# A change to a kernel

A Trainium2 kernel in Tile. Each change is traced through the code before it is run; then its result is given, and at the end why.

## The inputs

From the reference program:

~~~python
D_MODEL = 1024
BATCH = 1
SEQ = 256
DEPTH = 2
GRID_W = 64
CTX_LEN = 256
NORM_EPS = 1e-6
RW_HEAD_DIM = 64
RW_DIM = D_MODEL // 2
RW_HEADS = RW_DIM // RW_HEAD_DIM
RW_LORA_W = 32
RW_LORA_A = 32
RW_LORA_G = 96
RW_GN_EPS = 64e-5
RW_COLS = 3 * RW_DIM + 2 * RW_LORA_W + 2 * RW_LORA_A + RW_LORA_G
RW_SPLITS = (RW_DIM, 2 * RW_DIM, 3 * RW_DIM, 3 * RW_DIM + 2 * RW_LORA_W, 3 * RW_DIM + 2 * RW_LORA_W + 2 * RW_LORA_A)
MB_HEAD_DIM = 64
MB_DIM = D_MODEL // 2
MB_HEADS = MB_DIM // MB_HEAD_DIM
MB_GROUPS = 2
MB_STATE = 128
MB_CONV = 5
MB_CHUNK = 128
MB_XBC = MB_DIM + 2 * MB_GROUPS * MB_STATE
MB_COLS = MB_DIM + MB_XBC + 2 * MB_HEADS
MB_SPLITS = (MB_DIM, MB_DIM + MB_XBC)
MIX_IN = RW_COLS + MB_COLS
MIX_OUT = RW_DIM + MB_DIM
NA_HEAD_DIM = 64
NA_HEADS = D_MODEL // NA_HEAD_DIM
NA_KH = 8
NA_KW = 16
NA_QB = 16
NA_KB = 32
D_FF = 2816
N_EXPERTS = 8
TOP_K = 2
kernel_name = 'hybrid_rwkv7_mamba2_natten_moe_dit'
~~~

The reference program's inputs, by name, type and shape:

~~~text
x: float32 [1, 256, 1024]
c: float32 [1, 1024]
ctx: float32 [1, 256, 1024]
c_ctx: float32 [1024]
w_ada: float32 [2, 1024, 6144]
b_ada: float32 [2, 6144]
norm_mix: float32 [2, 1024]
norm_ffn: float32 [2, 1024]
norm_final: float32 [1024]
mix_w_in: float32 [1, 1024, 3312]
mix_w_out: float32 [1, 1024, 1024]
rw_mu: float32 [1, 2, 1760]
rw_w0: float32 [1, 2, 512]
rw_w_up: float32 [1, 2, 32, 512]
rw_a0: float32 [1, 2, 512]
rw_a_up: float32 [1, 2, 32, 512]
rw_g_up: float32 [1, 96, 512]
rw_k_k: float32 [1, 512]
rw_k_a: float32 [1, 512]
rw_r_k: float32 [1, 2, 8, 64]
rw_gn_w: float32 [1, 512]
rw_gn_b: float32 [1, 512]
mb_conv_w: float32 [1, 5, 1024]
mb_conv_b: float32 [1, 1024]
mb_dt_bias: float32 [1, 2, 8]
mb_a_log: float32 [1, 2, 8]
mb_d: float32 [1, 8]
mb_norm_w: float32 [1, 512]
ffn_w1: float32 [1, 1024, 2816]
ffn_w3: float32 [1, 1024, 2816]
ffn_w2: float32 [1, 2816, 1024]
na_w_qkv: float32 [1, 1024, 3072]
na_w_out: float32 [1, 1024, 1024]
na_rpb: float32 [1, 16, 15, 31]
moe_router_w: float32 [1, 1024, 8]
moe_router_b: float32 [1, 8]
moe_w1: float32 [1, 8, 1024, 2816]
moe_w3: float32 [1, 8, 1024, 2816]
moe_w2: float32 [1, 8, 2816, 1024]
~~~

## The kernel

This version passes the check below. Parts that the changes do not touch are left out, as marked.

~~~python
from contextlib import ExitStack
import concourse.bass as bass
import concourse.tile as tile
from concourse import mybir
from concourse._compat import with_exitstack
from concourse.masks import make_identity
F32 = mybir.dt.float32
F32R = mybir.dt.float32r
I32 = mybir.dt.int32
AF = mybir.ActivationFunctionType
OP = mybir.AluOpType
AX = mybir.AxisListType
PSUM = bass.MemoryType.PSUM
D = 1024
KO = 8
NT = 512
FF = 2816
# ... lines 18 to 21 left out
def hybrid_kernel(ctx, tc, a, out):
    nc = tc.nc
    V, S, G, T, SY = nc.vector, nc.scalar, nc.gpsimd, nc.tensor, nc.sync
# ... lines 25 to 82 left out
    Z_COLS = 3312
    zplan = [("dt", 3296, 16), ("B", 2784, 256), ("C", 3040, 256), ("x", 2272, 256), ("x", 2528, 256),
# ... lines 85 to 87 left out
    KS = range(KO)
    ada = {(0, 0): ada_chunks(0, 0)}
    ZM = 7
    zm_ch = [col_chunks(a["mix_w_in"], 0, Z_COLS, c0, w, KS) for _, c0, w in zplan[:ZM]]
# ... lines 92 to 99 left out
    for seg in range(2):
# ... lines 101 to 104 left out
        for ft in (range(0, 6), range(6, 12), range(12, 18), range(18, 22)):
            up = [[col_chunks(a[n], 0, FF, 128 * f, 256, KS) for n in ("ffn_w1", "ffn_w3")] for f in ft[::2]]
# ... lines 107 to 113 left out
    FB = [(f, min(512, FF - f)) for f in range(0, FF, 512)]
    moe_ch = []
    for e in range(NE):
        up = []
# ... lines 118 to 135 left out
    za = pool(zas, "za", "right")
    zcs = ctx.enter_context(ExitStack())
    zc = pool(zcs, "zc", "right")
# ... lines 139 to 146 left out
    def bank(tag="a"):
        turn[0] += 1
        tag = tag.split()[turn[0] % len(tag.split())]
        return pp.tile([128, 512], F32, name=tag, tag=tag, bufs=BANKS[tag])
    ident = cst.tile([128, 128], F32, name="ident")
# ... lines 152 to 164 left out
    for seg in range(2):
        xts.append(s0.tile([128, 2, D], F32, name=f"xt{seg}"))
# ... lines 167 to 169 left out
    def rows(name, ap, n, width=128, split=None):
# ... lines 171 to 174 left out
        t, at = groups[-1]
        dst = t[at:at + n, 0:width]
        if split:
            dst = dst.rearrange("p (a b) -> p a b", b=split)
# ... lines 179 to 210 left out
    for seg in range(2):
# ... lines 212 to 221 left out
        for k in range(0, KO, 2):
# ... lines 223 to 226 left out
            dst = xn[seg][:, k:k + 2, :].rearrange("p k t -> p (k t)")
# ... lines 228 to 237 left out
    G.iota(s8, pattern=[[128, 4], [1, 128]], base=0, channel_multiplier=-64, allow_small_or_imprecise_dtypes=True)
    V.tensor_scalar(sel8, s8, 0.0, None, op0=OP.is_ge)
    V.tensor_scalar(s8, s8, 64.0, None, op0=OP.is_lt)
# ... lines 241 to 251 left out
    mods = [cst.tile([128, 48, 2], F32, name=f"mod{l}") for l in range(2)]
    def ada_part(l, q):
        p = bank()
        for ko in range(KO):
            for h in range(2):
                w = get_raw(ada[l, q][ko][h])
                for x in range(2):
                    j = 2 * h + x
                    T.matmul(p[32 * j:32 * j + 32, :], cpad[:, ko, :], w[:, 512 * x:512 * x + 512], start=ko == 0,
                             stop=ko == KO - 1, skip_group_check=True)
# ... lines 262 to 264 left out
        pick = ident.rearrange("p (j n) -> p j n", n=32)[:, :, 0:2]
        for b in range(4):
            T.matmul(p2[:, 8 * b:8 * b + 8], m[:, 128 * b:128 * b + 128], pick, start=True, stop=True)
        dst = mods[l][:, 16 * q:16 * q + 16, :].rearrange("p (j b) r -> p j b r", b=4)
        src = p2[:, 0:32].rearrange("p (b j r) -> p j b r", j=4, r=2)
        bias = pv(f"ba{l}", 16 * q, 16).rearrange("p (j b) -> p j b", b=4)
        for r in range(2):
            V.tensor_tensor(dst[:, :, :, r], src[:, :, :, r], bias, OP.add)
    def scale_cols(l, which, name):
        g = cst.tile([128, KO, 2], F32, name=f"g{l}{which}")
        V.scalar_tensor_tensor(g, mods[l][:, which * 8:which * 8 + 8, :], 1.0,
                               pv(name, 0, 8)[:, :, None].to_broadcast([128, KO, 2]), OP.add, OP.mult)
        return g
    MOD = (1, 0)
    def finish_rstd(pool_, st, n, mul, add):
        k = st.shape[1]
        r = pool_.tile([128, 4, 8], F32, name="rstd", tag="rstd", bufs=2)[:, :k, :n]
        V.tensor_scalar(r, st, mul, add, op0=OP.mult, op1=OP.add)
# ... lines 283 to 285 left out
    def rows_of(r, o, tag="a"):
        _, k, n = r.shape
        p = bank(tag)
        for t in range(k):
            T.transpose(p[0:n, 128 * t:128 * t + 128], r[:, t, :], ident)
        V.tensor_copy(o[0:n, 0:128 * k], p[0:n, 0:128 * k])
        return o
    def norm_mod(h, m, g, shift, hi, lo, pool_, o=0, tag="a", eng=None):
        st = bank(tag)
        step = KO if eng else 2
        for k0 in range(0, KO, step):
# ... lines 297 to 302 left out
            for j in range(2):
                for t in range(2):
                    T.matmul(st[:, t:t + 1], sq[:, j, 128 * t:128 * t + 128], ones[:, 0:1], start=k0 + j + t == 0,
                             stop=k0 + step + j == KO + 1 and t == 1, skip_group_check=True)
        r = finish_rstd(pool_, st[:, 0:2].rearrange("p (t n) -> p t n", n=1), 1, 1.0 / D, EPS)
# ... lines 308 to 310 left out
        for ko in range(KO):
# ... lines 312 to 315 left out
            S.activation(x, t, AF.Identity, bias=b)
            if lo is not None:
                V.scalar_tensor_tensor(lo[:, ko, o:o + 256], t, b, x.bitcast(F32), OP.add, OP.subtract)
    def split(hi, lo, src, eng="v"):
        if eng == "v":
            V.tensor_copy(hi, src)
        else:
            S.activation(hi, src, AF.Copy)
        V.tensor_tensor(lo, src, hi.bitcast(F32), OP.subtract)
    def split_ws(i, eng=None):
# ... lines 326 to 332 left out
        for k0 in range(0, n, step):
            m = min(step, n - k0)
            ks = slice(k0 // w0, (k0 + m) // w0)
            x = w[:, ks]
            hi, lo = (wpool[0].tile([128, size], F32R, name=x, tag=x, bufs=nsplit[0])[:, :m] for x in ("whi", "wlo"))
            if len(shape) == 2:
                hi, lo = (y.rearrange("p (k m) -> p k m", m=w0) for y in (hi, lo))
            if i in pool_hi:
                G.tensor_copy(hi, x)
            else:
                S.activation(hi, x, AF.Copy)
            on_pool = 0 <= i - mo_first and (lambda n, k: n<30 and n%3==0)(i - mo_first, k0 // step)
            (G if on_pool else eng or V).tensor_tensor(lo, x, hi.bitcast(F32), OP.subtract)
            out_.append((ks, hi, lo))
# ... lines 347 to 381 stand in the diff
    zg = [zo[seg].tile([96, 256], F32, name=f"zg{seg}") for seg in range(2)]
    sz = zo2.tile([128, 4, NT], F32, name="sz")
    xm = zo2.tile([128, 4, NT], F32, name="xm")
    Bm = zo2.tile([128, 2, NT], F32, name="Bm")
    Cm = zo2.tile([128, 2, NT], F32, name="Cm")
    zdt = zo2.tile([16, NT], F32, name="zdt")
    def segs(x):
        return x.rearrange("p (s t) -> p s t", s=2)
    def shift(d, z, mt, m):
        q = slice(0, m)
        z = z[q]
        S.activation(d, z, AF.Identity, scale=c0v[q, mt:mt + 1])
        V.scalar_tensor_tensor(d[:, 1:], z[:, :255], pv("mup", mt, 1, q), d[:, 1:], OP.mult, OP.add)
        V.scalar_tensor_tensor(d[:, :255], z[:, 1:], pv("mun", mt, 1, q), d[:, :255], OP.mult, OP.add)
    def conv(dst, p, ct):
        S.activation(dst, p, AF.Identity, scale=cwh[:, 16 + ct:17 + ct], bias=cbh[:, ct:ct + 1])
        d, z = segs(dst), segs(p)
# ... lines 399 to 403 left out
        silu2(dst, dst)
    def silu2(dst, half):
        t = zc.tile([128, NT], F32, name="th", tag="th", bufs=2)
        S.activation(t, half, AF.Tanh)
        V.scalar_tensor_tensor(dst, t, 1.0, half, OP.add, OP.mult)
# ... lines 409 to 412 left out
    def z_use(kind, c0, w):
        def use(m, p):
            m0 = 128 * m
            ft = (c0 + m0) // 128
            if kind == "lora":
                for seg in range(2):
                    shift((zg if m else zl)[seg], p[:, 256 * seg:256 * seg + 256], 12 + m, min(w - m0, 128))
            elif kind in "rkv":
                dst = {"r": rT, "k": kT, "v": vT}[kind]
                for seg in range(2):
                    shift(dst[seg][:, ft % 4, :], p[:, 256 * seg:256 * seg + 256], ft, 128)
            elif kind == "dt":
                S.activation(zdt, p[0:16], AF.Copy)
            elif kind == "g":
                half = zc.tile([128, NT], F32, name="gh", tag="th", bufs=2)
                S.activation(half, p, AF.Copy, scale=0.5)
                silu2(sz[:, (c0 + m0 - 1760) // 128, :], half)
            else:
                ct = (c0 + m0 - 2272) // 128
                conv(xm[:, ct, :] if ct < 4 else (Bm[:, ct - 4, :] if ct < 6 else Cm[:, ct - 6, :]), p, ct)
        return use
# ... lines 434 to 436 left out
    for h in range(2):
        G.iota(io[64 * h:64 * h + 64, :, 0:64], pattern=[[0, 2], [1, 64]], base=0, channel_multiplier=-1,
               allow_small_or_imprecise_dtypes=True)
    sgn = c0.tile([128, 1], F32, name="sgn")
    V.memset(sgn[0:64], -0.5)
    V.memset(sgn[64:128], 1.0)
    V.tensor_scalar(mk[:, 0, :], io[:, 0, 0:64], 0.0, sgn, op0=OP.is_ge, op1=OP.mult)
    V.tensor_scalar(mk[:, 1, :], io[:, 1, 0:64], 0.0, sgn, op0=OP.is_gt, op1=OP.mult)
    mkf = mk.rearrange("p a t -> p (a t)")
    tri = []
    for d in range(2):
        io1 = io
        t1 = c0.tile([128, 2, 65], F32, name=f"tri{d}")
        base, cm = ((0, 1), (127, -1))[d]
        G.iota(io1, pattern=[[-64, 2], [-1, 65]], base=base, channel_multiplier=cm, allow_small_or_imprecise_dtypes=True)
        V.tensor_scalar(t1, io1, 0.0, DECAY, op0=OP.is_lt, op1=OP.mult)
        G.iota(io2, pattern=[[-64, 2], [0, 65]], base=base - 32, channel_multiplier=cm, allow_small_or_imprecise_dtypes=True)
        V.tensor_scalar(io2, io2, 0.0, DECAY, op0=OP.is_lt, op1=OP.mult)
# ... lines 455 to 461 stand in the diff
    S.dma_start(up[0:64, :], a["rw_w_up"][0].rearrange("d l c -> (d l) c"))
    S.dma_start(up[64:128, :], a["rw_a_up"][0].rearrange("d l c -> (d l) c"))
    gup = mkp.tile([96, 512], F32, name="gup")
    S.dma_start(gup, a["rw_g_up"][0])
    mbs = ctx.enter_context(ExitStack())
    mb = pool(mbs, "mb", "right")
    def bt(shape, name, tag=None, bufs=1):
        return mb.tile(shape, F32, name=name, tag=tag or name, bufs=bufs)
    tm2 = []
    df = bt([128, 128], "df")
    G.iota(df, pattern=[[1, 128]], base=0, channel_multiplier=-1, allow_small_or_imprecise_dtypes=True)
    for d in range(2):
        m = bt([128, 128], f"tmk{d}")
        V.tensor_scalar(m, df, 0.0, None, op0=(OP.is_ge, OP.is_le)[d])
        tm2.append(m)
# ... lines 477 to 483 left out
    for j in range(4):
        T.transpose(p[:, 16 * j:16 * j + 16], zdt[:, 128 * j:128 * j + 128], ident[0:16, 0:16])
    x = bt([128, 4, 16], "dx")
    V.tensor_tensor(x, p[:, 0:64].rearrange("p (j n) -> p j n", n=16), dtb[:, None, :].to_broadcast([128, 4, 16]), OP.add)
    u = bt([128, 4, 16], "du")
    V.scalar_tensor_tensor(u, x, -1.0, x, OP.mult, OP.max)
    S.activation(u, u, AF.Exp, scale=-1.0)
    w = bt([128, 4, 16], "dw")
    V.tensor_scalar(w, u, 2.0, None, op0=OP.add)
# ... lines 493 to 500 left out
    V.tensor_scalar(x, x, 0.0, None, op0=OP.max)
# ... lines 502 to 504 left out
    V.tensor_tensor(Ad, dts, ang[:, None, :].to_broadcast([128, 4, 16]), OP.mult)
# ... lines 506 to 514 left out
    V.tensor_tensor(dec, tot, cs, OP.subtract)
# ... lines 516 to 519 left out
    for j in range(4):
        T.transpose(p[0:16, 128 * j:128 * j + 128], cs[:, j, :], ident)
    csr = bt([16, NT], "csr", "cb", bufs=2)
    V.tensor_copy(csr, p[0:16])
    G.dma_start(cscr, csr)
    order = ([0, 1, 2, 3], [1, 0, 3, 2])
    for g_ in range(2):
        hq = slice(4 * g_, 4 * g_ + 4)
        Btk = bt([128, 4, 128], "Btk")
        p = bank("b")
        for j in range(4):
            T.transpose(p[:, 128 * j:128 * j + 128], Bm[:, g_, 128 * j:128 * j + 128], ident)
        S.activation(Btk, p.rearrange("p (j n) -> p j n", j=4), AF.Copy)
# ... lines 533 to 535 left out
        for jj in range(2):
            p = bank("b")
            for k in range(2):
                for h in range(2):
                    T.transpose(p[:, 256 * k + 128 * h:256 * k + 128 * h + 128],
                                xm[:, 2 * g_ + h, 256 * jj + 128 * k:256 * jj + 128 * k + 128], ident)
            for k in range(2):
                j = 2 * jj + k
                for d in range(2):
                    V.tensor_tensor(Xd[d][:, j], p[:, 256 * k:256 * k + 256].rearrange("p (h f) -> p h f", f=64),
                                    dts[:, j, 8 * d + 4 * g_:8 * d + 4 * g_ + 4, None].to_broadcast([128, 4, 64]), OP.mult)
        for i in range(3):
            for d in range(2):
                j = order[d][i]
                n_ = slice(8 * d + 4 * g_, 8 * d + 4 * g_ + 4)
                xd = bt([128, 4, 64], "xdd", bufs=2)
                G.tensor_tensor(xd, Xd[d][:, j], dec[:, j, n_, None].to_broadcast([128, 4, 64]), OP.mult)
# ... lines 553 to 557 left out
                else:
                    G.tensor_tensor(Sst[d][i], Sst[d][i - 1], etot[:, j, n_, None].to_broadcast([128, 4, 64]), OP.mult)
# ... lines 560 to 563 left out
        for j in range(4):
            js = slice(128 * j, 128 * j + 128)
            T.matmul(p[:, js], Bm[:, g_, js], Cm[:, g_, js], start=True, stop=True)
        for d in range(2):
            V.tensor_tensor(Gm[d], p.rearrange("p (j t) -> p j t", j=4), tm2[d][:, None, :].to_broadcast([128, 4, 128]),
                            OP.mult)
        for hp in (2 * g_, 2 * g_ + 1):
            Yp = bank("ch")
            for d in range(2):
                LE = []
                for p_ in range(2):
                    n = 8 * d + 2 * hp + p_
                    cb = bt([128, NT], "cb", bufs=2)
                    G.dma_start(cb, dram_row(cscr, n))
                    ec = bt([128, NT], "ec", bufs=3)
                    S.activation(ec, cb, AF.Exp)
                    lt = bt([128, 4, 128], "lt", bufs=4)
                    for j in range(4):
                        V.tensor_scalar(lt[:, j, :], cb[:, 128 * j:128 * j + 128], cs[:, j, n:n + 1], 0.0,
                                        op0=OP.subtract, op1=OP.min)
                    S.activation(lt, lt, AF.Exp)
                    V.tensor_tensor(lt, lt, Gm[d], OP.mult)
                    G.tensor_tensor(ec, ec, Cm[:, g_, :], OP.mult)
                    LE.append((lt, ec))
                for j in range(4):
                    js = slice(128 * j, 128 * j + 128)
                    for p_, (lt, ec) in enumerate(LE):
                        T.matmul(Yp[64 * p_:64 * p_ + 64, js], Xd[d][:, j, 2 * hp + p_ - 4 * g_, :], lt[:, j, :],
                                 start=d + j == 0, stop=False, skip_group_check=True)
                    if (d, j) in Sin:
                        for p_, (lt, ec) in enumerate(LE):
                            T.matmul(Yp[64 * p_:64 * p_ + 64, js], Sin[d, j][:, 2 * hp + p_ - 4 * g_, :], ec[:, js],
                                     start=False, stop=d == 1 and j == 3, skip_group_check=True)
            for seg in range(2):
                y = moS[seg][:, 4 + hp, :]
                tk = slice(256 * seg, 256 * seg + 256)
                V.scalar_tensor_tensor(y, xm[:, hp, tk], mbd[:, hp:hp + 1], Yp[:, tk], OP.mult, OP.add)
                V.tensor_tensor(y, y, sz[:, hp, tk], OP.mult)
        st = bank("b")
        for h in range(2):
            sq = bt([128, NT], "sqm", "cb", bufs=2)
            for seg in range(2):
                S.activation(sq[:, 256 * seg:256 * seg + 256], moS[seg][:, 4 + 2 * g_ + h, :], AF.Square)
            for j in range(4):
                T.matmul(st[:, j:j + 1], sq[:, 128 * j:128 * j + 128], ones[:, 0:1],
                         start=h == 0 and j == 0, stop=h == 1 and j == 3, skip_group_check=True)
        r = finish_rstd(mb, st[:, 0:4].rearrange("p (j n) -> p j n", n=1), 1, 1.0 / 256, EPS)
        rt = rows_of(r, bt([1, NT], "rowst", "lt", bufs=4), "b")
        p = bank("b")
        T.matmul(p, ones[0:1, :], rt[0:1, :], start=True, stop=True)
        for hp in (2 * g_, 2 * g_ + 1):
            for seg in range(2):
                y = moS[seg][:, 4 + hp, :]
                V.scalar_tensor_tensor(y, y, pv("mnw", hp), p[:, 256 * seg:256 * seg + 256], OP.mult, OP.mult)
    mbs.close()
    zs2.close()
    def key_norms(seg):
        st = bank("y")
        for hp in range(4):
            sq = c0.tile([128, 256], F32, name="sqk", tag="scr", bufs=1)
            S.activation(sq, kT[seg][:, hp, :], AF.Square, scale=pv("kk", hp))
            for t in range(2):
                T.matmul(st[:, 8 * t + 2 * hp:8 * t + 2 * hp + 2], sq[:, 128 * t:128 * t + 128], blk[:, ::64],
                         start=hp == 0 and t == 0, stop=hp == 3 and t == 1, skip_group_check=True)
        r = mkp.tile([128, 2, 8], F32, name="rk8")
        S.activation(r, st[:, 0:16].rearrange("p (t n) -> p t n", t=2), AF.Sqrt)
        V.tensor_scalar(r, r, 1e-12, None, op0=OP.max)
        V.reciprocal(r, r)
# ... lines 632 to 638 stand in the diff
            for seg in range(2):
                S.activation(zl[seg][0:64, :], zl[seg][0:64, :], AF.Tanh)
                S.activation(zg[seg], zg[seg], AF.Tanh, scale=0.5)
                G.tensor_scalar(zg[seg], zg[seg], 0.5, 0.5, op0=OP.mult, op1=OP.add)
    zcs.close()
    zas.close()
    mxs = ctx.enter_context(ExitStack())
    mxp = [pool(mxs, "mx0")]
    NB = [4, 2]
    TG = {"yrw": "ic", "sqf": "sg", "rh": "kd", "tm": "w0p", "rb": "sg", "Xu": "Xu", "Au": "Au", "X0": "Au"}
    def mt(shape, name, tag=None, bufs=1):
        return mxp[0].tile(shape, F32, name=name, tag=tag or TG.get(name, name), bufs=bufs)
    a0h = c0.tile([128, 8], F32, name="a0h")
    V.tensor_scalar(a0h, pv("a0", 0, 8), 0.5, None, op0=OP.mult)
    kah = c0.tile([128, 4], F32, name="kah")
# ... lines 654 to 662 stand in the diff
        return x.rearrange("p (c t) -> p c t", t=64)
    RB = "b"
    def prepare(seg, hp, krow, parts):
        AAm, bonus, g, e0 = parts
        i = hp % 2
        bonus, g, e0 = bonus[:, i], g[:, i], e0[:, i]
        r_, k_, v_, zl_ = rT[seg][:, hp, :], kT[seg][:, hp, :], vT[seg][:, hp, :], zl[seg]
        f0 = 128 * hp
        AR = mt([128, 2, 4, 128], "AR", bufs=NB[0])
        w0p = mt([128, 2, 128], "w0p")
        G.dma_start(w0p, dram(a["rw_w0"], f0, [[0, 128], [512, 2], [1, 128]]))
        vr = mt([128, 256], "vr", bufs=2)
        S.activation(vr, v_[:, ::-1], AF.Copy)
        kk = mt([128, 256], "kk")
        p = bank(RB)
# ... lines 678 to 699 stand in the diff
        V.scalar_tensor_tensor(ic, ic, 1.0, kk[:, None, :].to_broadcast([128, 2, 256]), OP.add, OP.mult)
        EE = mt([128, 2, 2, 4, 65], "EE")
        for d in range(2):
            p = bank(RB)
            for t in range(2):
                T.matmul(p[:, 130 * t:130 * t + 130], sg[:, d, 1 - t if d else t, :], tri[d], start=True, stop=True)
            for s_ in range(2):
                S.activation(EE[:, s_, d].rearrange("p c t -> p (c t)"), p[:, 0:260], AF.Exp, scale=(1.0, -1.0)[s_])
        Ep, En = EE[:, 0], EE[:, 1]
        V.tensor_tensor(g[:, :, 0:3], Ep[:, :, 0:3, 64], En[:, :, 1:4, 0], OP.mult)
        V.tensor_copy(g[:, :, 3], Ep[:, :, 3, 64])
        V.tensor_copy(e0, En[:, :, 0, 0])
        BK = mt([128, 2, 4, 128], "BK")
        BG = mt([128, 2, 4, 128], "BG", bufs=2)
        for d in range(2):
            V.tensor_tensor(BK[:, d, :, 0:64], timed(ic[:, d], d), En[:, d, :, 1:65], OP.mult)
            V.tensor_tensor(BK[:, d, :, 64:128], timed(kd[:, d], d), En[:, d, :, 1:65], OP.mult)
            V.tensor_tensor(AR[:, d, :, 64:128], timed(kk, d), Ep[:, d, :, 0:64], OP.mult)
            V.tensor_tensor(AR[:, d, :, 0:64], timed(r_, d), Ep[:, d, :, 1:65], OP.mult)
            G.tensor_tensor(BG[:, d], BK[:, d], g[:, d, :, None].to_broadcast([128, 4, 128]), OP.mult)
            ps = [bank("ch b") for p_ in range(2)]
            for c in range(4):
                for p_ in range(2):
                    q = slice(64 * p_, 64 * p_ + 64)
                    T.matmul(ps[p_][:, 128 * c:128 * c + 128], BK[q, d, c, :], AR[q, d, c, :], start=True, stop=True)
            for p_ in range(2):
                u = 16 * i + 8 * d + 4 * p_
                V.tensor_tensor(AAm[:, u:u + 4, :], ps[p_].rearrange("p (c x) -> p c x", c=4),
                                mkf[:, None, :].to_broadcast([128, 4, 128]), OP.mult)
        V.tensor_tensor(kd, kd, r_[:, None, :].to_broadcast([128, 2, 256]), OP.mult)
        rb = mt([128, 2, 128], "rb")
        for d in range(2):
            G.tensor_scalar(rb[:, d, :], blk, pv("rk", 4 * d + hp), None, op0=OP.mult)
        p = bank(RB)
        for d in range(2):
# ... lines 735 to 740 stand in the diff
        i = hp % 2
        for d in range(2):
            p = bank(tag)
            for c in range(4):
                T.transpose(p[:, 128 * c:128 * c + 128], BG[:, d, c, :], ident)
            S.activation(TB[:, 8 * d:8 * d + 8, :].rearrange("q (p c) f -> q c p f", c=4),
                         p.rearrange("q (c p f) -> q c p f", c=4, p=2), AF.Copy, scale=sgn)
# ... lines 748 to 756 stand in the diff
        for h, AA in enumerate(AAs):
            for i in range(2):
                o = 64 * h + 32 * i
                V.transpose(out=Au[o:o + 32], in_=AA[32 * i:32 * i + 32, :, 64 + 32 * i:96 + 32 * i].rearrange("p u t -> p t u"))
        Xu = mt([n_, 32, 32], "Xu")
        G.memset(Xu, 0.0)
        G.memset(Xu.rearrange("p t s -> p (t s)")[:, ::33], 1.0)
        for s in range(31):
            n, m = 31 - s, s + 1
            tm = mt([n_, 256], "tm")[:, :n * m].rearrange("p (a b) -> p a b", b=m)
            V.tensor_tensor(tm, Au[:, s + 1:, s:s + 1].to_broadcast([n_, n, m]),
                            Xu[:, s:s + 1, 0:m].to_broadcast([n_, n, m]), OP.mult)
            V.tensor_tensor(Xu[:, s + 1:, 0:m], Xu[:, s + 1:, 0:m], tm, OP.add)
        return Xu
    def unpack(AA, Xu, h):
        X0 = mt([64, 32, 32], "X0")
        o = 64 * h
        V.transpose(out=X0[0:32].rearrange("p u s -> p s u"), in_=Xu[o:o + 32].rearrange("u t s -> u s t"))
        for i in range(2):
            q = slice(32 * i, 32 * i + 32)
# ... lines 777 to 794 stand in the diff
        ws = [(i, d, p_) for i in range(2) for d in range(2) for p_ in range(2)]
        first = seg == 0 and c == 0
# ... lines 797 to 836 stand in the diff
            x = AAm[:, 4 * w + c, 0:64]
            T.matmul(Y[q, n0:n0 + 64], TA[:, 4 * w + c, :], x[:, ::-1] if d else x, start=p_ not in ystart,
                     stop=False, skip_group_check=True)
            ystart.add(p_)
        if not first:
            for k in range(4):
# ... lines 843 to 850 stand in the diff
        yf = y.rearrange("p i t -> p (i t)")
        S.activation(yf, Y, AF.Copy)
        p = bank(FB)
        T.matmul(p, blk, yf, start=True, stop=True)
        V.scalar_tensor_tensor(yf, p, -1.0 / 64, yf, OP.mult, OP.add)
        sq = mt([128, 512], "sqf", "Au" if own else None)
        S.activation(sq, yf, AF.Square)
        st = bank(FB)
        for t in range(4):
            T.matmul(st[:, 2 * t:2 * t + 2], sq[:, 128 * t:128 * t + 128], blk[:, ::64], start=t == 0, stop=t == 3,
                     skip_group_check=True)
        r = finish_rstd(mxp[0], st[:, 0:8].rearrange("p (t n) -> p t n", t=4), 2, 1.0 / 64, 64e-5)
        rt = rows_of(r, mt([2, 512], "rowst", "Au" if own else TG.get("sqf", "sqf")), FB)
        p = bank(FB)
        T.matmul(p, sel8[0:2, 0, :], rt, start=True, stop=True)
        V.tensor_tensor(yf, yf, p, OP.mult)
        for i in range(2):
            hp = 2 * h2 + i
            V.tensor_scalar(y[:, i], y[:, i], pv("gnw", hp), pv("gnb", hp), op0=OP.mult, op1=OP.add)
        V.tensor_tensor(y, y, bonus, OP.add)
        p = bank(FB)
        for i in range(2):
            hp = 2 * h2 + i
            T.matmul(p[:, 256 * i:256 * i + 256], gup[:, 128 * hp:128 * hp + 128], zg[seg], start=True, stop=True)
        V.tensor_tensor(moS[seg][:, 2 * h2:2 * h2 + 2, :], y, p.rearrange("p (i t) -> p i t", i=2), OP.mult)
    def mixer(seg):
        for group in ([(0, 1)], [(0,), (1,)])[seg]:
            st = {}
            for h2 in group:
                tag = "b" if len(group) > 1 and h2 else "ch"
                parts = (mt([128, 32, 128], "AA", bufs=NB[1]), moS[seg][:, 2 * h2:2 * h2 + 2, :],
                         mt([128, 2, 2, 4], "gdec", bufs=2), mt([128, 2, 2], "e0", bufs=2))
                pre = [prepare(seg, 2 * h2 + i, krow[seg], parts) for i in range(2)]
                st[h2] = [parts, pre, tag]
                if len(group) == 1:
                    Xu = invert([parts[0]])
                TA = mt([128, 32, 64], "TA", bufs=len(group))
                TB = [mt([128, 16, 64], "TB", ("EE", "BK")[i] if tag == "b" else f"TB{i}") for i in range(2)]
                for i in range(2):
                    operands(seg, 2 * h2 + i, (TA, TB), tag, *pre[i][1:])
                st[h2].append((TA, TB))
            if len(group) > 1:
                Xu = invert([st[h2][0][0] for h2 in group])
            for h, h2 in enumerate(group):
                AA = st[h2][0][0]
                merge(AA, unpack(AA, Xu, h), st[h2][2])
                st[h2].append((bank(("y", "b")[h]), set()))
            for c in range(4):
                for h2 in group:
                    (AA, bonus, g, e0), pre, tag, (TA, TB), (Y, ystart) = st[h2]
                    chain(seg, h2, c, (AA, TA, TB, g, e0), [x[0] for x in pre], Y, ystart, tag)
            for h, h2 in enumerate(group):
                finish(seg, h2, st[h2][4][0], st[h2][0][1], ("y", "b")[h])
    mixer(0)
    for l, q in ((0, 1), (0, 2), (1, 0), (1, 1), (1, 2)):
        ada_part(l, q)
    mxs.close()
    z0s.close()
    mxp[0] = pool(mxs, "mx1")
    NB[:] = 2, 1
    TG.clear()
    TG.update(Xu="EE", Au="BK", X0="BK")
    mixer(1)
    hcs = ctx.enter_context(ExitStack())
    hcp = pool(hcs, "hcp", "right")
    fs = ctx.enter_context(ExitStack())
    fp = pool(fs, "fp", "right")
    g0f = scale_cols(0, 4, "nf0")
    def ft_(shape, name, dt=F32, bufs=1, tag=None):
        return fp.tile(shape, dt, name=name, tag=tag or name, bufs=bufs)
    def residual(l, which, seg):
        def use(ft, p):
            h = hS[seg][:, ft, :]
            V.scalar_tensor_tensor(h, p, mods[l][:, 8 * which + ft, MOD[seg]:MOD[seg] + 1], h, OP.mult, OP.add)
        return use
    def load_h(seg, xt):
        hS[seg] = (hcp, res)[seg].tile([128, KO, 256], F32, name="h", tag=("hc", "h8")[seg])
        for t in range(2):
            G.dma_start(xt[t], a[("ctx", "x")[seg]][0, 128 * t:128 * t + 128, :])
        for k in range(0, KO, 2):
            p = bank()
            for j in range(2):
                for t in range(2):
                    T.transpose(p[:, 256 * j + 128 * t:256 * j + 128 * t + 128], xt[t][:, 128 * (k + j):128 * (k + j) + 128], ident)
            S.activation(hS[seg][:, k:k + 2, :].rearrange("p k t -> p (k t)"), p, AF.Copy)
    def mix_ffn(seg, fill=None):
        x = ft_([128, KO, 256], "xH", F32R), ft_([128, KO, 256], "xL", F32R), TOK
        for k in range(0, KO, 4):
            split(x[0][:, k:k + 4, :], x[1][:, k:k + 4, :], moS[seg][:, k:k + 4, :], "s")
        for i, chs in enumerate(mo_ch[seg]):
            project(chs, [x], lambda m, p: residual(0, 2, seg)(2 * i + m, p))
        x = ft_([128, KO, 256], "xH", F32R), ft_([128, KO, 256], "xL", F32R), TOK
        norm_mod(hS[seg], MOD[seg], g0f, mods[0][:, 24:32, :], x[0], x[1], fp, eng=(None, G)[seg])
        if fill:
            fill()
        for fr, up_, dn in f_ch[seg]:
            gg = ft_([128, 6, 256], "gH", F32R), ft_([128, 6, 256], "gL", F32R), TOK
            for i, (c1, c3) in enumerate(up_):
                s_ = ft_([128, 2, 256], "su", bufs=2)
                def gate(m, p):
                    if seg:
                        S.activation(s_[:, m], p, AF.Silu)
                    else:
                        S.activation(s_[:, m], p, AF.Tanh, scale=0.5)
                        V.scalar_tensor_tensor(s_[:, m], s_[:, m], 1.0, p, OP.add, OP.mult)
                def prod(m, p):
                    V.scalar_tensor_tensor(s_[:, m], s_[:, m], (0.5, 1.0)[seg], p, OP.mult, OP.mult)
                    if m:
                        split(gg[0][:, 2 * i:2 * i + 2, :], gg[1][:, 2 * i:2 * i + 2, :], s_, "s")
                project(c1, [x], gate)
                project(c3, [x], prod)
            for i, chs in enumerate(dn):
                project(chs, [gg], lambda m, p: residual(0, 5, seg)(2 * i + m, p))
# ... lines 964 to 972 left out
    G.iota(sl, pattern=[[1, 128]], base=1, channel_multiplier=0, allow_small_or_imprecise_dtypes=True)
# ... lines 974 to 981 left out
    nt([128, 256 + 2048], "bias", "xH0")
# ... lines 983 to 986 left out
    for n in range(3):
        nt([128, NT], "P", bufs=3)
# ... lines 989 to 992 left out
    norm_mod(hS[0], MOD[0], g1m, mods[1][:, 0:8, :], *xs1[0], npool, tag="ch", eng=G)
    def values_of(seg, xs, tag, gs=range(4)):
        xH, xL = xs
        for i in gs:
            chs = v_ch[seg][i]
            p = bank(tag)
            for k0, ci in chs:
                for ks, wh, wl in split_ws(ci):
                    for t in range(2):
                        ts_, os_ = slice(128 * t, 128 * t + 128), slice(256 * t, 256 * t + 256)
                        for k in range(ks.stop - ks.start):
                            ko = k0 + ks.start + k
                            for x, w in ((xH, wh), (xH, wl), (xL, wh)):
                                T.matmul(p[:, os_], x[:, ko, ts_], w[:, k, :], start=ko + t == 0 and x is xH and w is wh,
                                         stop=ko == KO - 1 and t == 1 and x is xL, skip_group_check=True)
            last = S.activation(v1[:, 2 * seg:2 * seg + 2, 256 * i:256 * i + 256], p.rearrange("p (t m) -> p t m", t=2), AF.Copy)
# ... lines 1009 to 1023 left out
    G.iota(ic1, pattern=[[1, 64]], base=0, channel_multiplier=0, allow_small_or_imprecise_dtypes=True)
# ... lines 1025 to 1028 left out
    V.tensor_scalar(ic1, ic1, 16.0, None, op0=OP.is_lt)
# ... lines 1030 to 1043 left out
    def use_k(seg):
        def use(ft, p):
            for j, q in enumerate(HALF):
                k = kS[ft][:, j, 256 * seg:256 * seg + 256]
                S.activation(k[q], p[q], AF.Copy)
                V.tensor_tensor(k[HALF[1 - j]], p[q], k[q].bitcast(F32), OP.subtract)
# ... lines 1050 to 1058 left out
    for seg in range(2):
        xH, xL = xs1[seg]
        for i, chs in enumerate(k_ch[seg]):
            project(chs, [(xH, xL, TOK)], lambda m, p: use_k(seg)(2 * i + m, p), tag="a b")
        if seg:
            for i, chs in enumerate(q_ch):
                project(chs, [(xH, xL, TOK)], lambda m, p: use_q(2 * i + m, p), tag="a b")
            last = qlast[0]
# ... lines 1067 to 1071 left out
    G.iota(ej, pattern=[[1, 8], [-1, 8]], base=0, channel_multiplier=0, allow_small_or_imprecise_dtypes=True)
    V.tensor_scalar(ej, ej, 0.0, None, op0=OP.is_gt)
    G.iota(ut, pattern=[[1, 128]], base=0, channel_multiplier=-1, allow_small_or_imprecise_dtypes=True)
    V.tensor_scalar(ut, ut, 0.0, None, op0=OP.is_gt)
# ... lines 1076 to 1079 left out
    for ko in range(KO):
# ... lines 1081 to 1084 left out
    bias = nt([128, 256 + 2048], "bias", "xH0")
# ... lines 1086 to 1090 left out
    def scores(n):
        hp, p_, qt = n // 4, n // 2 % 2, n % 2
# ... lines 1093 to 1106 left out
        S.activation(P, p, AF.Exp, scale=-1.0, bias=sm[:, 0:1], accum_out=sm[:, 1:2])
# ... lines 1108 to 1145 left out
    hl = hS[1]
# ... lines 1147 to 1165 left out
    for i, chs in enumerate(no_ch):
# ... lines 1167 to 1189 left out
    for t in range(2):
        ps = [bank("a"), bank("a")]
        for ko in range(KO):
# ... lines 1193 to 1210 left out
    last = V.tensor_scalar(asg, asg, 2.0, None, op0=OP.is_lt)
# ... lines 1212 to 1227 left out
    def gathered(es, ps_, tag="a", mid=None):
        for i, e in enumerate(es):
            for t in range(2):
                last = V.tensor_scalar(oh[:, t, 128 * i:128 * i + 128], sl, ps_[:, t, e:e + 1], None, op0=OP.is_equal)
# ... lines 1232 to 1263 left out
    def scatter(ps, scg, ns_=range(2)):
# ... lines 1265 to 1288 left out
        for _ in range(KO):
# ... lines 1290 to 1298 left out
    def final_norm():
        for t in range(2):
# ... lines 1301 to 1305 left out
            xs = et([128, 22, 128], "xo", ("gH", "gL")[t])
# ... lines 1307 to 1314 left out
    for e in range(NE):
        up, dn = moe_ch[e]
# ... lines 1317 to 1319 left out
        for (f, w), groups_ in zip(FB, up):
            ps = [bank("b"), bank("b")]
# ... lines 1322 to 1329 left out
            s_ = et([128, 512], "su", bufs=2)
# ... lines 1331 to 1337 left out
            src = p[:, 0:w].rearrange("p (k t) -> p k t", k=nb)
# ... lines 1339 to 1369 left out
        ps = [bank("ch"), bank("ch")]
        for h, chs in enumerate(dn):
# ... lines 1372 to 1384 left out
    with tc.If(rv > 128):
        for e in range(NE):
# ... lines 1387 to 1393 left out
            for f, w in FB:
                ps = [bank("b"), bank("b")]
# ... lines 1396 to 1403 left out
                s_ = et([128, 512], "su", bufs=2)
# ... lines 1405 to 1411 left out
            ps = [bank("ch"), bank("ch")]
# ... lines 1413 to 1442 left out
~~~

## The check

Each version is built for the chip and then run in the instruction-level simulator with its race detector on. The run must end, and the outputs must be finite and agree with the reference within bounds. A version can fail by a data race, a semaphore race, a deadlock, NaN or inf, wrong values, a read of memory that it has not written, or a refusal by the build. The simulator fills memory that was never written with NaN and refuses most reads of bytes that still belong to an earlier tile. Tile gives a tile its slot at its first write; tiles of one tag take their slots in the order in which the code first writes them, while other ready work may be reordered; a deadlock over slots is found when the kernel is built.

## Change 1, to the kernel above

~~~diff
--- before.py
+++ after.py
@@ -347,35 +347,38 @@
         return out_
     def project(chs, xs, use, w=256, tag="a"):
         ms = [(m0, min(w, m0 + 128)) for m0 in range(0, w, 128)]
-        bs = [bank(tag) for _ in ms] if len(xs) == 2 else [bank(tag)]
+        x = xs[0]
+        n = x[2].stop - x[2].start
+        per = 512 // n
+        bs = [bank(tag) for _ in ms[::per]]
         k00 = chs[0][0]
         kn = chs[-1][0] + stream[chs[-1][1]][1][0] - k00
         begun = set()
         for k0, ci in chs:
             for ks, wh, wl in split_ws(ci):
                 for i, (m0, m1) in enumerate(ms):
+                    bi, o = i // per, n * (i % per)
                     for k in range(ks.stop - ks.start):
                         kx = k0 + ks.start + k - k00
                         for w_, part in ((wh, 0), (wh, 1), (wl, 0)):
-                            for j, x in enumerate(xs):
-                                bi, o = (i, 256 * j) if len(xs) == 2 else (0, 256 * i)
-                                last = kx == kn - 1 and w_ is wl and (j == 1 if len(xs) == 2 else i == len(ms) - 1)
-                                T.matmul(bs[bi][0:m1 - m0, o:o + 256], w_[:, k, m0:m1], x[part][:, kx, x[2]],
-                                         start=bi not in begun, stop=last, skip_group_check=True)
-                                begun.add(bi)
+                            last = kx == kn - 1 and w_ is wl and (i % per == per - 1 or i == len(ms) - 1)
+                            T.matmul(bs[bi][0:m1 - m0, o:o + n], w_[:, k, m0:m1], x[part][:, kx, x[2]],
+                                     start=bi not in begun, stop=last, skip_group_check=True)
+                            begun.add(bi)
         for i in range(len(ms)):
-            use(i, bs[i] if len(xs) == 2 else bs[0][:, 256 * i:256 * i + 256])
+            use(i, bs[i // per][:, n * (i % per):n * (i % per) + n])
     ada_part(0, 0)
     g0m = scale_cols(0, 1, "nm0")
     TOK = slice(0, 256)
-    aS = [[p_.tile([128, KO, 256], F32R, name=f"a{n}{seg}") for n in "hl"] + [TOK] for seg, p_ in enumerate((zc, za))]
+    aS = [p_.tile([128, KO, NT], F32R, name=f"a{n}") for n, p_ in (("h", zc), ("l", za))] + [slice(0, NT)]
     for ko in range(KO):
         for seg in range(2):
             m = MOD[seg]
             t = xn[seg][:, ko, :]
-            S.activation(aS[seg][0][:, ko, :], t, AF.Identity, scale=g0m[:, ko, m:m + 1], bias=mods[0][:, ko, m:m + 1])
+            ah, al = (x[:, ko, 256 * seg:256 * seg + 256] for x in aS[:2])
+            S.activation(ah, t, AF.Identity, scale=g0m[:, ko, m:m + 1], bias=mods[0][:, ko, m:m + 1])
             V.tensor_scalar(t, t, g0m[:, ko, m:m + 1], mods[0][:, ko, m:m + 1], op0=OP.mult, op1=OP.add)
-            (V, G)[seg].tensor_tensor(aS[seg][1][:, ko, :], t, aS[seg][0][:, ko, :].bitcast(F32), OP.subtract)
+            (V, G)[seg].tensor_tensor(al, t, ah.bitcast(F32), OP.subtract)
     s0s.close()
     rT, kT, vT = [[zo[seg].tile([128, 4, 256], F32, name=f"{n}T{seg}") for seg in range(2)] for n in "rkv"]
     zl = [zo[seg].tile([128, 256], F32, name=f"zl{seg}") for seg in range(2)]
@@ -455,7 +458,7 @@
         V.tensor_tensor(t1, t1, io2, OP.subtract)
         tri.append(t1.rearrange("p a t -> p (a t)"))
     for i in range(ZM):
-        project(zm_ch[i], aS, z_use(*zplan[i]), w=zplan[i][2], tag="a a y")
+        project(zm_ch[i], [aS], z_use(*zplan[i]), w=zplan[i][2], tag="a a y")
     mks = ctx.enter_context(ExitStack())
     mkp = pool(mks, "mkp")
     up = mkp.tile([128, 512], F32, name="up")
@@ -632,7 +635,7 @@
         return rows_of(r, mkp.tile([8, 256], F32, name=f"krow{seg}"), "y")
     krow = []
     for chs, z in zip(zr_ch, zplan[ZM:]):
-        project(chs, aS, z_use(*z), w=z[2], tag="a a y")
+        project(chs, [aS], z_use(*z), w=z[2], tag="a a y")
         if z[:2] == ("v",1280):
             krow += [key_norms(seg) for seg in range(2)]
         if z[0] == "lora":
@@ -654,9 +657,7 @@
     V.tensor_scalar(kah, pv("ka", 0, 4), 0.5, None, op0=OP.mult)
     omk = c0.tile([128, 4], F32, name="omk")
     V.tensor_scalar(omk, kah, -1.0, 1.0, op0=OP.mult, op1=OP.add)
-    Sb = [mkp.tile([128, 8, 128], F32, name=f"Sb{i}") for i in range(2)]
-    for s_ in Sb:
-        G.memset(s_, 0.0)
+    Sb = [mkp.tile([128, 8, 64], F32, name=f"Sb{i}") for i in range(2)]
     def timed(x, d):
         if d:
             x = x[:, ::-1]
@@ -678,22 +679,22 @@
         T.matmul(p[:, 0:256], sel8[:, hp, :], krow, start=True, stop=True)
         V.scalar_tensor_tensor(kk, k_, pv("kk", hp), p[:, 0:256], OP.mult, OP.mult)
         sg = mt([128, 2, 2, 128], "sg")
+        ic = mt([128, 2, 256], "ic")
+        ps = [bank(RB) for d in range(2)]
+        for t in range(2):
+            for d in range(2):
+                q = slice(32 * d, 32 * d + 32)
+                T.matmul(ps[d][:, 128 * t:128 * t + 128], zl_[q, 128 * t:128 * t + 128], up[q, f0:f0 + 128], start=True, stop=True)
+        pi = [bank("ch b") for d in range(2)]
         for d in range(2):
-            p = bank(RB)
-            for t in range(2):
-                T.matmul(p[:, 128 * t:128 * t + 128], zl_[32 * d:32 * d + 32, 128 * t:128 * t + 128],
-                         up[32 * d:32 * d + 32, f0:f0 + 128], start=True, stop=True)
-            V.tensor_tensor(sg[:, d], p[:, 0:256].rearrange("p (t f) -> p t f", t=2),
+            q = slice(64 + 32 * d, 96 + 32 * d)
+            T.matmul(pi[d][:, 0:256], up[q, f0:f0 + 128], zl_[q, :], start=True, stop=True)
+        for d in range(2):
+            V.tensor_tensor(sg[:, d], ps[d][:, 0:256].rearrange("p (t f) -> p t f", t=2),
                             w0p[:, d:d + 1, :].to_broadcast([128, 2, 128]), OP.add)
+            S.activation(ic[:, d, :], pi[d][:, 0:256], AF.Tanh, scale=0.5, bias=a0h[:, 4 * d + hp:4 * d + hp + 1])
         S.activation(sg, sg, AF.Tanh, scale=0.5)
         V.tensor_scalar(sg, sg, 0.5, 0.5, op0=OP.mult, op1=OP.add)
-        ic = mt([128, 2, 256], "ic")
-        for d in range(2):
-            p = bank(RB)
-            T.matmul(p[:, 0:256], up[64 + 32 * d:96 + 32 * d, f0:f0 + 128],
-                     zl_[64 + 32 * d:96 + 32 * d, :], start=True, stop=True)
-            S.activation(ic[:, d, :], p[:, 0:256], AF.Tanh, scale=0.5,
-                         bias=a0h[:, 4 * d + hp:4 * d + hp + 1])
         kd = mt([128, 2, 256], "kd")
         V.tensor_scalar(kd, ic, kah[:, hp:hp + 1], omk[:, hp:hp + 1], op0=OP.mult, op1=OP.add)
         V.tensor_tensor(kd, kd, k_[:, None, :].to_broadcast([128, 2, 256]), OP.mult)
@@ -735,6 +736,7 @@
             T.matmul(p[:, 0:256], rb[:, d, :], kd[:, d, :], start=d == 0, stop=d == 1)
         V.tensor_tensor(bonus, p[:, 0:256], v_, OP.mult)
         return AR, BG, vr
+    HALVES = (slice(0, 64), slice(64, 128))
     def operands(seg, hp, parts, tag, BG, vr):
         TA, TB = parts
         TB = TB[hp % 2]
@@ -748,9 +750,11 @@
             p = bank(tag)
             vt = vr if d else vT[seg][:, hp, :]
             for c in range(4):
-                T.matmul(p[64:128, 128 * c:128 * c + 128], vt[:, 64 * c:64 * c + 64], ident, start=True, stop=True)
-            S.activation(TA[64:128, 16 * i + 8 * d:16 * i + 8 * d + 8, :].rearrange("q (p c) f -> q c p f", c=4),
-                         p[64:128].rearrange("q (c p f) -> q c p f", c=4, p=2), AF.Copy)
+                q = HALVES[1 - c % 2]
+                T.matmul(p[q, 128 * (c // 2):128 * (c // 2) + 128], vt[:, 64 * c:64 * c + 64], ident, start=True, stop=True)
+            for e in range(2):
+                S.activation(TA[64:128, 16 * i + 8 * d:16 * i + 8 * d + 8, :].rearrange("q (p c) f -> q c p f", c=4)[:, e::2],
+                             p[HALVES[1 - e], 0:256].rearrange("q (c p f) -> q c p f", c=2, p=2), AF.Copy)
     def invert(AAs):
         n_ = 64 * len(AAs)
         Au = mt([n_, 32, 32], "Au")
@@ -777,18 +781,27 @@
             V.transpose(out=AA[q, :, 64 + 32 * i:96 + 32 * i].rearrange("p u t -> p t u"), in_=Xu[o + 32 * i:o + 32 * i + 32])
         return X0
     def merge(AA, X0, tag):
-        for h in range(2):
-            p = bank(tag)
-            for u in range(16):
-                T.matmul(p[32:64, 32 * u:32 * u + 32], AA[0:32, 16 * h + u, 96:128], X0[0:32, 16 * h + u, :], start=True,
-                         stop=True, tile_position=(0, 32))
-            S.activation(X0[32:64, 16 * h:16 * h + 16, :], p[32:64].rearrange("p (u s) -> p u s", s=32), AF.Copy)
-        for h in range(2):
-            p = bank(tag)
-            for u in range(16):
-                T.matmul(p[0:32, 32 * u:32 * u + 32], X0[32:64, 16 * h + u, :], AA[32:64, 16 * h + u, 96:128], start=True,
-                         stop=True, tile_position=(32, 0))
-            S.activation(AA[0:32, 16 * h:16 * h + 16, 96:128], p[0:32].rearrange("p (u t) -> p u t", t=32), AF.Copy)
+        p = bank(tag)
+        for k in range(8):
+            for j in range(4):
+                u = 8 * j + k
+                T.matmul(p[32 * j:32 * j + 32, 32 * k:32 * k + 32], AA[0:32, u, 96:128], X0[0:32, u, :], start=True,
+                         stop=True, tile_position=(0, 32 * j))
+        for j in range(4):
+            copy(j % 2, X0[32:64, 8 * j:8 * j + 8, :], p[32 * j:32 * j + 32, 0:256].rearrange("p (u s) -> p u s", s=32))
+        p = bank(tag)
+        for k in range(8):
+            for j in range(4):
+                u = 8 * j + k
+                T.matmul(p[32 * j:32 * j + 32, 32 * k:32 * k + 32], X0[32:64, u, :], AA[32:64, u, 96:128], start=True,
+                         stop=True, tile_position=(32, 32 * j))
+        for j in range(4):
+            copy(j % 2, AA[0:32, 8 * j:8 * j + 8, 96:128], p[32 * j:32 * j + 32, 0:256].rearrange("p (u t) -> p u t", t=32))
+    def copy(on_v, dst, src):
+        if on_v:
+            V.tensor_copy(dst, src)
+        else:
+            S.activation(dst, src, AF.Copy)
     def chain(seg, h2, c, parts, ARs, Y, ystart, tag):
         AAm, TA, TB, g, e0 = parts
         TAu = TA.rearrange("q (w c) f -> q w c f", c=4)
@@ -797,40 +810,39 @@
         hs = slice(4 * h2, 4 * h2 + 4)
         s_, sn = Sb[c % 2][:, hs], Sb[1 - c % 2][:, hs]
         if seg and c == 0:
-            for p_ in range(2):
-                q = slice(64 * p_, 64 * p_ + 64)
-                V.tensor_tensor(s_[q, :, q], s_[q, :, q],
-                                e0[q].rearrange("p i d -> p (i d)")[:, :, None].to_broadcast([64, 4, 64]), OP.mult)
-        rh = mt([64, 8, 64], "rh")
+            V.tensor_tensor(s_, s_, e0.rearrange("p i d -> p (i d)")[:, :, None].to_broadcast([128, 4, 64]), OP.mult)
+        rh = mt([64, 2, 4, 64], "rh")
         Rp = bank(tag)
-        for w in range(8):
-            T.matmul(Rp[0:64, 64 * w:64 * w + 64], AAm[64:128, 4 * w + c, 64:128], TA[64:128, 4 * w + c, :],
-                     start=w == 0, stop=first and w == 7, skip_group_check=True, tile_position=(64, 0))
+        for w, (i, d, p_) in enumerate(ws):
+            k = 2 * i + d
+            T.matmul(Rp[HALVES[p_], 64 * k:64 * k + 64], AAm[64:128, 4 * w + c, 64:128], TA[64:128, 4 * w + c, :],
+                     start=k == 0, stop=first and k == 3, skip_group_check=True, tile_position=(64, 64 * p_))
         if not first:
             for k in range(4):
-                T.matmul(Rp[0:64, 128 * k:128 * k + 128], ARs[k // 2][:, k % 2, c, 64:128], s_[:, k, :],
-                         start=False, stop=k == 3, skip_group_check=True)
-        V.tensor_copy(rh, Rp[0:64].rearrange("p (w f) -> p w f", f=64))
+                for q in HALVES:
+                    T.matmul(Rp[q, 64 * k:64 * k + 64], ARs[k // 2][q, k % 2, c, 64:128], s_[q, k, :],
+                             start=False, stop=k == 3, skip_group_check=True)
+        for p_ in range(2):
+            copy(1 - p_, rh[:, p_], Rp[HALVES[p_], 0:256].rearrange("p (k f) -> p k f", f=64))
         p = bank(tag)
-        for w in range(8):
-            T.matmul(p[0:64, 64 * w:64 * w + 64], AAm[0:64, 4 * w + c, 64:128], rh[:, w, :],
-                     start=True, stop=True, tile_position=(0, 0))
-        S.activation(TAu[0:64, :, c, :], p[0:64].rearrange("p (w f) -> p w f", f=64), AF.Copy)
+        for w, (i, d, p_) in enumerate(ws):
+            k = 2 * i + d
+            T.matmul(p[HALVES[p_], 64 * k:64 * k + 64], AAm[0:64, 4 * w + c, 64:128], rh[:, p_, k, :],
+                     start=True, stop=True, tile_position=(0, 64 * p_))
+        for p_ in range(2):
+            copy(1 - p_, TAu[0:64, p_::2, c, :], p[HALVES[p_], 0:256].rearrange("p (k f) -> p k f", f=64))
         if not (seg == 1 and c == 3):
             SP = bank(tag)
             for w, (i, d, p_) in enumerate(ws):
                 k = 2 * i + d
                 T.matmul(SP[64 * p_:64 * p_ + 64, 64 * k:64 * k + 64], TB[w // 4][:, 4 * (w % 4) + c, :],
                          TA[:, 4 * w + c, :], start=True, stop=True)
-            for p_ in range(2):
-                q = slice(64 * p_, 64 * p_ + 64)
-                src = SP[q, 0:256].rearrange("p (k f) -> p k f", k=4)
-                if first:
-                    V.tensor_copy(sn[q, :, q], src)
-                else:
-                    V.tensor_tensor(sn[q, :, q], s_[q, :, q],
-                                    g[q].rearrange("p i d c -> p (i d) c")[:, :, c:c + 1].to_broadcast([64, 4, 64]), OP.mult)
-                    V.tensor_tensor(sn[q, :, q], src, sn[q, :, q], OP.add)
+            src = SP[:, 0:256].rearrange("p (k f) -> p k f", k=4)
+            if first:
+                V.tensor_copy(sn, src)
+            else:
+                V.tensor_tensor(sn, s_, g.rearrange("p i d c -> p (i d) c")[:, :, c:c + 1].to_broadcast([128, 4, 64]), OP.mult)
+                V.tensor_tensor(sn, src, sn, OP.add)
         for w, (i, d, p_) in enumerate(ws):
             n0 = 256 * i + 64 * (3 - c if d else c)
             q = slice(64 * p_, 64 * p_ + 64)
@@ -843,8 +855,9 @@
                 d = k % 2
                 n0 = 256 * (k // 2) + 64 * (3 - c if d else c)
                 x = ARs[k // 2][:, d, c, 0:64]
-                T.matmul(Y[:, n0:n0 + 64], s_[:, k, :], x[:, ::-1] if d else x,
-                         start=False, stop=c == 3 and k == 3, skip_group_check=True)
+                for q in HALVES:
+                    T.matmul(Y[q, n0:n0 + 64], s_[q, k, :], x[q, ::-1] if d else x[q],
+                             start=False, stop=c == 3 and k == 3, skip_group_check=True)
     def finish(seg, h2, Y, bonus, FB):
         own = seg == 0 and h2
         y = mt([128, 2, 256], "yrw", "Xu" if own else None)
~~~

### Trace

**Step 1. The hunks.**
- `project`: one operand of width `n`, `per = 512 // n` output blocks per bank; `aS` becomes `ah` (pool `zc`) and `al` (pool `za`), each `[128, 8, 512]` F32R.
- Two calls now pass `[aS]`, tag `"a a y"`.
- `Sb` shrinks to `[128, 8, 64]`; its `G.memset` is removed.
- `prepare`: `ps` (two tiles of tag `b`) and `pi` (tags `ch`, `b`) are all written before their readers; `ic` is declared earlier.
- `HALVES` added; `operands` spreads four matmuls over both partition halves, with two copies.
- `merge`: one bank per stage, four column tiles, new `copy` on VectorE or ScalarE.
- `chain`: `Rp`, `p` and `rh` are laid out by half; the state matmuls into `Rp` and `Y` become K=64 pairs.

**Step 2. `project`.** With `[aS]`: n=512, per=1, one bank per 128-column block, o=0. The output is 512 fp32, exactly one bank. For `dt` (w=16) there is one block, and `z_use` reads `p[0:16]`, which is written. Segment 0 lies in columns 0:256 and segment 1 in 256:512, as `ah, al` are filled, matching `p[:, 256 * seg:...]`. With `TOK`: n=256, per=2, `ms[::2]` gives one bank, o=0 and 256, and `start` fires only on the first matmul, the old single-operand path. Space: `zc` held two tiles of 8×256×4 = 8192 B and now holds one of 16384 B; `za` likewise. Neither pool grows.

**Step 3. `prepare` slots.** `ps[0]`, `ps[1]` and one `pi` make three tiles of tag `b`. `BANKS` is in lines left out. Can the third block for ever if `b` has two slots? It waits for the release of `ps[0]`, whose only reader is `V.tensor_tensor(sg[:, d], ps[d]...)`. That needs `w0p` and the `sg` slot, last held by the previous call's `rb`, whose matmuls precede these. Nothing there depends on `pi`, so no cycle forms. The row tiles at 0, 32, 64 and 96 write `ps[0]`, `ps[1]`, `pi[0]`, `pi[1]`, four separate tiles; a reused bank is written only after the VectorE read.

**Step 4. `operands`.** c=0 → partitions 64:128, columns 0:128; c=1 → 0:64, 0:128; c=2 → 64:128, 128:256; c=3 → 0:64, 128:256. For e=0 the copy reads `HALVES[1]` into chunks 0 and 2; for e=1 `HALVES[0]` into chunks 1 and 3. The pairing is right and all of columns 0:256 is written. K is 128, so there is a single row tile. The e=1 copy moves partitions 0:64 to 64:128 on ScalarE; on such a shift the Trainium skill does not say, so this point stays open, with each operand a plain dim-0 slice.

**Step 5. `merge`.** u = 8j+k: (k=0, j=0) u=0; (k=3, j=2) u=19 at `p[64:96, 96:128]`; (k=7, j=3) u=31 at `p[96:128, 224:256]`. The copy j takes `p[32j:32j+32, 0:256]` into units 8j..8j+7, which agrees. Row position 0 matches `AA[0:32]`, row position 32 matches `X0[32:64]`, and column `32 * j` matches the output's start partition. Each stage uses one row tile in its own bank. Every matmul is `start=True, stop=True`, which clears bits and leaves data. The alternating ScalarE and VectorE reads of one PSUM tile are serialised by Tile.

**Step 6. `Sb` without the memset.** seg 0, c=0 (`first`): `s_` is not read; `V.tensor_copy(sn, src)` writes `Sb[1][:, hs]` on all 128 partitions from `SP[:, 0:256]`, which the eight matmuls cover. c=1 reads `Sb[1]` and writes `Sb[0]`. c=3 writes `Sb[0]`, which seg 1, c=0 scales and reads. Both `hs` ranges go through this sequence, so every read has a writer.

**Step 7. Values in `chain`.** w = 4i+2d+p_ = 2k+p_. The old block-diagonal product gave half q as `AR[q]ᵀ · s_[q, k, q]`; the new matmul computes that directly into `Rp[q, 64k:64k+64]`. `rh[:, p_, k, :]` and `TAu[0:64, p_::2, c, :]` index k consistently. `start=k == 0` fires at w=0 (quadrants 0–1) and w=1 (quadrants 2–3); the Trainium skill, "PSUM — Partial Sum Buffer", says the clear covers the bank only on the quadrants written, so the second start leaves the first half's bits. The arithmetic matches the old version.

**Step 8. Row tiles on `Rp`.** Do two row tiles write one bank with nothing between them? Trip seg 0, h2=0, c=1:
- w=6: K=64 from partitions 64:128, `tile_position=(64, 0)`, writes `Rp[0:64, 192:256]`.
- w=7: position (64, 64), writes `Rp[64:128, 192:256]`.
- next, k=0, q=0:64: `ARs[0][q, 0, c, 64:128]` and `s_[q, 0, :]` start at partition 0, so position (0, 0), K=64, M=64, writes `Rp[0:64, 0:64]`.
- then q=64:128: position (64, 64), writes `Rp[64:128, 0:64]`; the rows alternate 0, 64 through k=3.

So row tile 64 (w=0, 2, 4, 6) and row tile 0 both write quadrants 0–1 of the same bank, in the same 64×64 tiling, and w=0 even shares its columns with the k=0 accumulation. The same PSUM page states that different row tiles may not access one bank at the same time, that software must synchronise them, and that two such writes in one tiling mode on one bank × quadrant were measured to collide. The Trainium skill, "TensorE: Matmul & The Clock Gate", says matmuls start and end in program order, but also that those on different tiles run concurrently, starting a few nanoseconds apart; order alone does not remove the overlap. Tile gives two TensorE instructions queue order only. The (0, 0) matmul waits on `s_` from VectorE, written in the previous chunk, which does not place it after w=6. No other engine touches `Rp` between them. In the old code the follower used all 128 rows, a different tiling. The new pair is unordered, on every trip with `first` false.

**Step 9. Row tiles on `Y`.** The new `for q in HALVES` loop alternates positions (0, 0) and (64, 64) back to back into one bank. The quadrants differ, 0–1 against 2–3, so this breaks the per-bank form of the rule, though not the measured per-quadrant case. It comes after step 8 in the same trip. The `p` stage uses row 0 only, and `SP` uses K=128.

**Step 10. Weighing.** Space, slots, flags, values and first writes close in steps 2 to 7. The ScalarE partition shift of step 4 is an open, smaller chance of a refusal by the build. The fault shown by the printed lines is step 8: unsynchronised writes from row tiles 64 and 0 into the same bank and quadrants of `Rp`, first met at seg 0, c=1, and present in the code on every schedule. Step 9 is a weaker second instance. The forecast is a PSUM bank conflict reported as a data race; a pass remains possible if the detector counts TensorE queue order as sufficient here.

Verdict before the run: it fails with a data race (chance of passing: 27 in 100).

### Result

The version failed with a data race.

~~~text
PsumBankConflict: PSUM bank conflict (core 0): PE WRITE(ch_3051) and the earlier PE WRITE(ch_3051) both use PSUM bank 5, partitions 0-31, and nothing orders them: the earlier instruction is PE instruction #1416 and engine PE is only synchronized with PE instructions through #1400. PSUM collision: two Tensor Engine matmuls from different row tiles (stationary operands at SBUF partitions 64 and 0, tiling mode 64x64) write the same PSUM bank quadrant (partitions 0-63 and 0-63) without ordering. The PE array runs different row tiles of one tiling mode concurrently; on trn2 this is NRT error 1004 (PSUM_COLLISION) at 4 or more fp32 columns per matmul and silently wrong sums at 1-2 columns.
Prior Instruction I-3058 :  PE Matmult out=[dt.float32@ch_3051_set+192:[[512, 64], [1, 64]]] in=[dt.float32@TA_2418_set+132672:[[2048, 64], [1, 64]], dt.float32@AA_2237_set+265408:[[4096, 64], [1, 64]]] start_tensor_calc=False stop_tensor_calc=False tile_size=(64, 64) tile_position=(64, 0) 
Current Instruction I-3060 :  PE Matmult wait:S[DVE_49]>=584 out=[dt.float32@ch_3051_set:[[512, 64], [1, 64]]] in=[dt.float32@Sb1_2236_set:[[512, 64], [1, 64]], dt.float32@AR_2240_set+192:[[1024, 64], [1, 64]]] start_tensor_calc=False stop_tensor_calc=False tile_size=(64, 64) tile_position=(0, 0) 
~~~

## Trying a fix

Step 8 found this: in `ch_3051`, a `Rp` tile, I-3058 is w=6 from row tile 64 and I-3060 is the k=0 state matmul from row tile 0. A repair must move row tile 0 to its own tile. Step 9's `Y` halves share no quadrant and stay.

~~~diff
--- before.py
+++ after.py
@@ -813,16 +813,25 @@
             V.tensor_tensor(s_, s_, e0.rearrange("p i d -> p (i d)")[:, :, None].to_broadcast([128, 4, 64]), OP.mult)
         rh = mt([64, 2, 4, 64], "rh")
+        if not first:
+            Rq = bank(tag)
+            for k in range(4):
+                T.matmul(Rq[0:64, 64 * k:64 * k + 64], ARs[k // 2][0:64, k % 2, c, 64:128], s_[0:64, k, :],
+                         start=True, stop=True)
+            copy(0, rh[:, 0], Rq[0:64, 0:256].rearrange("p (k f) -> p k f", f=64))
         Rp = bank(tag)
         for w, (i, d, p_) in enumerate(ws):
             k = 2 * i + d
             T.matmul(Rp[HALVES[p_], 64 * k:64 * k + 64], AAm[64:128, 4 * w + c, 64:128], TA[64:128, 4 * w + c, :],
-                     start=k == 0, stop=first and k == 3, skip_group_check=True, tile_position=(64, 64 * p_))
+                     start=k == 0, stop=k == 3 and (first or p_ == 0), skip_group_check=True, tile_position=(64, 64 * p_))
         if not first:
             for k in range(4):
-                for q in HALVES:
-                    T.matmul(Rp[q, 64 * k:64 * k + 64], ARs[k // 2][q, k % 2, c, 64:128], s_[q, k, :],
-                             start=False, stop=k == 3, skip_group_check=True)
-        for p_ in range(2):
-            copy(1 - p_, rh[:, p_], Rp[HALVES[p_], 0:256].rearrange("p (k f) -> p k f", f=64))
+                T.matmul(Rp[64:128, 64 * k:64 * k + 64], ARs[k // 2][64:128, k % 2, c, 64:128], s_[64:128, k, :],
+                         start=False, stop=k == 3, skip_group_check=True)
+        r0 = Rp[0:64, 0:256].rearrange("p (k f) -> p k f", f=64)
+        if first:
+            copy(1, rh[:, 0], r0)
+        else:
+            V.tensor_tensor(rh[:, 0], r0, rh[:, 0], OP.add)
+        copy(0, rh[:, 1], Rp[64:128, 0:256].rearrange("p (k f) -> p k f", f=64))
         p = bank(tag)
         for w, (i, d, p_) in enumerate(ws):
~~~

`Rp` now receives row tile 64 only and `Rq` row tile 0 only; the sum for the first half is finished on VectorE with one PSUM input. `Rq` is copied out before `Rp` is first written, so one free slot of the tag is enough even where `Y` holds another `b` slot. The remaining risks are the `Y` pairs, if the check went by whole bank, and another fault that this one hid. A pass is likely. Chance of passing: 83 in 100.

The patched version passed the check.

The run confirms that with `Rq` the check finds no conflict in `Rp` and no slot deadlock; it was not run on a chip. The patch cures the fault: row tile 0 has its own tile, read out by ScalarE. Where `first` is false it gives up PSUM accumulation for the first half, at one more bank tile and one more copy, with an add in place of the old VectorE copy. A tile of its own is one repair, not the only one that would do: the rule also allows two row tiles in one bank and quadrant when a wait orders their writes. That a slot is left for `Rq` beside `Y` rests on `BANKS`, which is not printed; the build found it so. Row tiles 0 and 64 still meet in one bank in the `Y` loop, the other place to mend under the per-bank rule.

## Why change 1 failed

The rule is in the message and the Trainium skill, "PSUM — Partial Sum Buffer": different row tiles of one tiling mode must not write one bank × quadrant unsynchronised. Before the change the state matmul read all 128 rows (`s_[:, k, :]`), another tiling mode, outside that rule. At 64 columns a chip raises error 1004 where the two writes overlap.

The trace in hindsight. Step 8 decided it and named the exact pair. One false detail, in step 3: the `sg` slot "last held by the previous call's `rb`" holds in `mixer(0)` only; after `TG.clear()` `rb` has its own tag. Step 3 also rested on the unprinted `BANKS`. Settled: the build accepts step 4's ScalarE partition shift; the detector does not take TensorE queue order as sufficient between different row tiles of one tiling mode on one bank and quadrant; step 9's `Y` loop stands unchanged in the patched version, which passes the check, so that pattern is no fault for the simulator, and the chip's behaviour there remains open.

To carry over. When a matmul is moved to fewer rows, as where K=128 is split into K=64 halves, list each new matmul's tile position and check whether an earlier or later matmul of the same tile size from another row position writes the same PSUM bank and quadrant with only TensorE queue order between them.
